# A change to a kernel

A Trainium2 kernel in Tile. Each change is traced through the code before it is run; then its result is given, and at the end why.

## The inputs

From the reference program:

~~~python
D_MODEL = 1024
BATCH = 1
SEQ = 512
DEPTH = 2
POOL_WINDOWS = (2, 4, 8, 16)
POOL_GROUPS = len(POOL_WINDOWS)
POOL_GROUP_DIM = D_MODEL // 8
POOL_DIM = POOL_GROUPS * POOL_GROUP_DIM
POOL_WMAX = max(POOL_WINDOWS)
HEAD_DIM = 64
N_Q_HEADS = D_MODEL // 128
N_KV_HEADS = 2
GQA_GROUP = N_Q_HEADS // N_KV_HEADS
ATTN_DIM = N_Q_HEADS * HEAD_DIM
KV_DIM = N_KV_HEADS * HEAD_DIM
WINDOW = 128
BLOCK = 128
ROPE_THETA = 500000.0
ROT_DIM = HEAD_DIM // 4
N_BRANCHES = 2
IN_DIM = POOL_DIM + ATTN_DIM + 2 * KV_DIM + N_BRANCHES * D_MODEL
D_FF = 2816
EPS = 1e-6
kernel_name = "hybrid_pool_swa_macaron"
_drawn_inputs = setup_inputs
def setup_inputs(seed: int = 0) -> dict:
    key = jax.random.key(seed)
    ks = jax.random.split(key, 17)
    f32 = jnp.float32
    def w(k, shape, fan_in):
        return jax.random.normal(k, shape, f32) * (fan_in ** -0.5)
    def gain(k, shape):
        return 1.0 + 0.05 * jax.random.normal(k, shape, f32)
    L = DEPTH
    return {
        "x": jax.random.normal(ks[0], (BATCH, SEQ, D_MODEL), f32),
        "ln_ffn1": gain(ks[1], (L, D_MODEL)),
        "w_ffn1_gu": w(ks[2], (L, D_MODEL, 2 * D_FF), D_MODEL),
        "w_ffn1_down": w(ks[3], (L, D_FF, D_MODEL), D_FF),
        "ln_mix": gain(ks[4], (L, D_MODEL)),
        "w_in": w(ks[5], (L, D_MODEL, IN_DIM), D_MODEL),
        "pool_w": w(ks[6], (L, POOL_GROUPS, POOL_GROUP_DIM, POOL_GROUP_DIM), POOL_GROUP_DIM),
        "pool_scale": 1.0 + 0.1 * jax.random.normal(ks[7], (L, POOL_DIM), f32),
        "w_pool_branch": w(ks[8], (L, POOL_DIM, D_MODEL), POOL_DIM),
        "q_norm": gain(ks[9], (L, HEAD_DIM)),
        "k_norm": gain(ks[10], (L, HEAD_DIM)),
        "sinks": 0.5 * jax.random.normal(ks[11], (L, N_Q_HEADS), f32),
        "w_attn_branch": w(ks[12], (L, ATTN_DIM, D_MODEL), ATTN_DIM),
        "w_out": w(ks[13], (L, D_MODEL, D_MODEL), D_MODEL),
        "ln_ffn2": gain(ks[14], (L, D_MODEL)),
        "w_ffn2_gu": w(ks[15], (L, D_MODEL, 2 * D_FF), D_MODEL),
        "w_ffn2_down": w(ks[16], (L, D_FF, D_MODEL), D_FF),
    }
def setup_inputs(seed=0):
    import zlib
    import numpy as np
    out = dict(_drawn_inputs(seed))
    spreads = {}
    factors = {'q_norm': 8.0, 'k_norm': 8.0, 'sinks': 49.945}
    for name, (base, spread) in spreads.items():
        noise = np.random.default_rng([zlib.crc32(name.encode()), seed]).standard_normal(out[name].shape)
        drawn = base * np.exp(spread * noise) if base else spread * noise
        out[name] = __import__('jax').numpy.asarray(drawn.astype(out[name].dtype))
    for name, factor in factors.items():
        out[name] = (out[name] * factor).astype(out[name].dtype)
    return out
~~~

## The kernel

This version passes the check below. Lines that stand in the diff are not repeated here, as marked.

~~~python
import numpy as np
import concourse.bass as bass
import concourse.tile as tile
from concourse import mybir
from concourse._compat import with_exitstack
F32 = mybir.dt.float32
F32R = mybir.dt.float32r
I32 = mybir.dt.int32
AF = mybir.ActivationFunctionType
ALU = mybir.AluOpType
AX = mybir.AxisListType
PSUM = bass.MemoryType.PSUM
P = 128
L = 2
S = 512
D = 1024
KT = D // P
FF = 2816
HALF = 11
NH = 2
NB = S // P
HQ = 8
HKV = 2
G = 4
HD = 64
# ... lines 26 to 38 stand in the diff
C_UT = C_LT + P
C_COS = C_UT + P
C_SIN = C_COS + NB * ROT
C_WC = C_SIN + NB * ROT
C_N = C_WC + 4 * 16
def _consts():
    c = np.zeros((P, C_N), np.float32)
    i = np.arange(P)
    c[:, C_ID:C_ID + P] = np.eye(P)
    c[:, C_LQ:C_LQ + P] = i[None, :] <= i[:, None]
    c[:, C_LT:C_LT + P] = i[:, None] <= i[None, :]
    c[:, C_UT:C_UT + P] = i[:, None] > i[None, :]
    inv = np.float32(500000.0) ** (-np.arange(0, ROT, 2, dtype=np.float32) / np.float32(ROT))
    ang = np.arange(S, dtype=np.float32)[:, None] * inv[None, :].astype(np.float32)
    cos, sin = np.cos(ang).astype(np.float32), np.sin(ang).astype(np.float32)
    cc = np.concatenate([cos, cos], 1).reshape(NB, P, ROT).transpose(1, 0, 2)
    ss = np.concatenate([-sin, sin], 1).reshape(NB, P, ROT).transpose(1, 0, 2)
    c[:, C_COS:C_COS + NB * ROT] = cc.reshape(P, -1)
    c[:, C_SIN:C_SIN + NB * ROT] = ss.reshape(P, -1)
    for g, w in enumerate(WIN):
        t = np.arange(16)
        c[:, C_WC + g * 16:C_WC + (g + 1) * 16] = (w / np.minimum(t + 1, w))[None, :]
    return c
class InOrder:
    def __init__(self, tc, engine):
        self.tc, self.engine = tc, engine
    def __getattr__(self, name):
        call = getattr(self.engine, name)
        return lambda *args, **kw: self.tc.keep_in_program_order(call(*args, **kw))
class Engines:
    def __init__(self, tc):
        nc = tc.nc
        self.tensor, self.vector, self.scalar, self.gpsimd, self.sync = (
            InOrder(tc, e) for e in (nc.tensor, nc.vector, nc.scalar, nc.gpsimd, nc.sync)
        )
@with_exitstack
# ... lines 75 to 81 stand in the diff
    vec = cp.tile([P, L, 3 * KT + 4], F32, name="vec")
    row = cp.tile([P, L, 2 * HD + HQ], F32, name="row")
    ones = cp.tile([P, P], F32, name="ones")
    x = xp.tile([P, KT, S], F32, name="x")
    nc.scalar.dma_start(out=vec, in_=vecs)
    nc.gpsimd.dma_start(out=row, in_=rows.rearrange("l n -> (l n)").partition_broadcast(P))
    nc.gpsimd.memset(ones, 1.0)
    nc.scalar.activation(out=sp.tile([P, 1], F32, name="warm"), in_=ones[:, 0:1], func=AF.Silu)
    ident = cst[:, C_ID:C_ID + P]
    def bc(ap, n, where=1):
        return ap.unsqueeze(where).broadcast_to([*ap.shape[:where], n, *ap.shape[where:]])
    def temp(name, dt=F32):
        return tp.tile([P, S], dt, name=name, tag="t")
    def split(hi, lo, src, scale=None):
        if scale is None:
            nc.scalar.copy(out=hi, in_=src)
            nc.vector.tensor_tensor(out=lo, in0=src, in1=hi.bitcast(F32), op=ALU.subtract)
        else:
            nc.scalar.activation(out=hi, in_=src, func=AF.Copy, scale=scale)
            nc.vector.scalar_tensor_tensor(
                out=lo, in0=src, scalar=scale, in1=hi.bitcast(F32), op0=ALU.mult, op1=ALU.subtract
            )
    class Weights:
        def __init__(self):
            self.plan, self.raw, self.done, self.at = [], [], [], 0
# ... lines 107 to 121 stand in the diff
                self.raw.append(wp.tile([P, CH], F32, name="raw"))
                nc.sync.dma_start(out=self.raw[-1][:, :n], in_=src)
        def new(self):
            self.done.append((wp.tile([P, CH], F32R, name="wh"), wp.tile([P, CH], F32R, name="wl")))
            return self.done[-1]
        def prep(self):
            c = len(self.done)
            if c < len(self.plan):
                wh, wl = self.new()
                n = self.plan[c][2]
                split(wh[:, :n], wl[:, :n], self.raw[c][:, :n])
                self.raw[c] = None
                self.load()
        def take(self, kind):
            c = self.at
            self.at += 1
            assert self.plan[c][0] == kind
            return self.done[c]
    W = Weights()
    def term(pt, i, n, wh, wl, ah, al):
# ... lines 142 to 156 stand in the diff
        t = sp.tile(list(v.shape), F32, name="rs_t%d" % v.shape[1])
        nc.vector.tensor_scalar(
            out=y.bitcast(I32), in0=v.bitcast(I32), scalar1=1, scalar2=None, op0=ALU.logical_shift_right
        )
        nc.vector.tensor_scalar(
            out=y.bitcast(I32), in0=y.bitcast(I32), scalar1=-1.0, scalar2=float(0x5F3759DF),
            op0=ALU.mult, op1=ALU.add,
        )
        for _ in range(3):
            nc.vector.tensor_tensor(out=t, in0=y, in1=y, op=ALU.mult)
            nc.vector.scalar_tensor_tensor(out=t, in0=t, scalar=-0.5, in1=v, op0=ALU.mult, op1=ALU.mult)
            nc.vector.scalar_tensor_tensor(out=y, in0=t, scalar=1.5, in1=y, op0=ALU.add, op1=ALU.mult)
    class Norm:
        def __init__(self, gain):
            self.gain = gain
            self.acc = None
        def split(self, k):
            if k == 0:
                self.h = xp.tile([P, KT, S], F32R, name="xgh")
                self.l = xp.tile([P, KT, S], F32R, name="xgl")
            split(self.h[:, k, :], self.l[:, k, :], x[:, k, :], scale=self.gain[:, k:k + 1])
        def square(self, k):
            if self.acc is None:
                self.acc = xp.tile([P, S], F32, name="ssq")
                nc.scalar.activation(out=self.acc, in_=x[:, k, :], func=AF.Square)
            else:
                sq = temp("sq")
                nc.scalar.activation(out=sq, in_=x[:, k, :], func=AF.Square)
                nc.vector.tensor_tensor(out=self.acc, in0=self.acc, in1=sq, op=ALU.add)
        def sums(self):
            pt = pa.tile([P, S], F32, name="pt_tp")
            for b in range(NB):
                nc.tensor.matmul(
                    pt[:, b:b + 1], self.acc[:, b * P:(b + 1) * P], ones[:, 0:1], start=True, stop=True
                )
            v = sp.tile([P, NB], F32, name="rs_v")
            nc.vector.tensor_scalar(
                out=v, in0=pt[:, :NB], scalar1=1.0 / D, scalar2=EPS, op0=ALU.mult, op1=ALU.add
            )
            self.rstd = xp.tile([P, NB], F32, name="rstd")
            rsqrt(self.rstd, v)
            self.diag = tp.tile([P, NB, P], F32, name="diag", tag="t")
            nc.vector.tensor_tensor(
                out=self.diag, in0=bc(ident, NB), in1=bc(self.rstd, P, 2), op=ALU.mult
            )
        def spread(self):
            pr = pa.tile([P, S], F32, name="pt_pv")
# ... lines 204 to 215 stand in the diff
        hid = {}
        def hidden(i, pg, pu):
            g, u = temp("g"), temp("u")
            nc.vector.tensor_tensor(out=g, in0=pg, in1=nm.R, op=ALU.mult)
            nc.scalar.activation(out=g, in_=g, func=AF.Silu)
            nc.vector.tensor_tensor(out=u, in0=pu, in1=nm.R, op=ALU.mult)
            nc.vector.tensor_tensor(out=u, in0=u, in1=g, op=ALU.mult)
            hid[i] = hp.tile([P, S], F32R, name=f"hh{i}"), hp.tile([P, S], F32R, name=f"hl{i}")
# ... lines 224 to 252 stand in the diff
                if h == NH - 1:
                    if nxt is not None:
                        nxt.split(m)
                        nxt.square(m)
                    if last:
                        nc.sync.dma_start(out=out[m * P:(m + 1) * P, :], in_=x[:, m, :])
                W.prep()
    @with_exitstack
    def mix(ctx, l, nm, nxt):
        mp = ctx.enter_context(tc.tile_pool(name="mp", bufs=1))
        rp = ctx.enter_context(tc.tile_pool(name="rp", bufs=RING))
        gains = row[:, l, 0:HD], row[:, l, HD:2 * HD]
        sinks = row[:, l, 2 * HD:]
        qs = [rp.tile([P, HQ, HD], F32, name="q", tag="r") for _ in range(NB)]
        wph, wpl = (rp.tile([P, 4 * P], F32R, name=n, tag="r") for n in ("wph", "wpl"))
        us = [rp.tile([P, S], F32, name="u", tag="r") for _ in WIN]
        kv = mp.tile([P, NB, 4, HD], F32, name="kv")
        qT = mp.tile([P, G, S], F32, name="qT")
        kT = mp.tile([P, S], F32, name="kT")
# ... lines 272 to 280 stand in the diff
                nx = temp("win")
                nc.vector.tensor_copy(out=nx[:, :step], in_=cur[:, :step])
                nc.vector.tensor_tensor(out=nx[:, step:], in0=cur[:, step:], in1=cur[:, :S - step], op=ALU.add)
                cur, step = nx, step * 2
            nc.vector.tensor_tensor(
                out=cur[:, 0:16], in0=cur[:, 0:16], in1=cst[:, C_WC + g * 16:C_WC + (g + 1) * 16], op=ALU.mult
            )
            d = temp("d")
            nc.vector.scalar_tensor_tensor(
                out=d, in0=cur, scalar=1.0 / w, in1=us[g], op0=ALU.mult, op1=ALU.subtract
            )
            dh, dl = temp("dh", F32R), temp("dl", F32R)
            split(dh, dl, d)
# ... lines 294 to 299 stand in the diff
            shape = [*z.shape[:-1], ROT]
            ra = sp.tile(shape, F32, name="ra", tag="ra")
            rb = sp.tile(shape, F32, name="rb", tag="rb")
            nc.vector.tensor_tensor(out=ra, in0=z[..., 0:ROT], in1=cos, op=ALU.mult)
# ... lines 304 to 310 stand in the diff
                nc.scalar.activation(out=sq, in_=qs[b], func=AF.Square)
                nc.vector.tensor_reduce(out=ss[:, b, 0:HQ], in_=sq, axis=AX.X, op=ALU.add)
            sq = tp.tile([P, NB, HKV, HD], F32, name="hsq", tag="t")
            nc.scalar.activation(out=sq, in_=kv[:, :, 0:HKV, :], func=AF.Square)
# ... lines 315 to 345 stand in the diff
            lo = max(b * P - P, 0)
            sc = pa.tile([P, G, 2 * P], F32, name="sc")
            for j in range(G):
                nc.tensor.matmul(
# ... lines 350 to 391 stand in the diff
            if b:
                nc.tensor.matmul(
                    pv[pr, :], kv[:, b - 1, 2 + h, :], p0.rearrange("p j t -> p (j t)"), start=True, stop=False
                )
# ... lines 396 to 513 stand in the diff
        nxt = Norm(gain(l, 1))
        ffn(nm, nxt, False)
        nm, nxt = nxt, Norm(gain(l, 2))
        mix(l, nm, nxt)
        nm, nxt = nxt, (Norm(gain(l + 1, 0)) if l + 1 < L else None)
        ffn(nm, nxt, l + 1 == L)
        nm = nxt
def _tiles(w):
    k, f = w.shape
    return w.reshape(k // P, P, f // P, P).transpose(2, 1, 0, 3)
def _pack(i):
    f32 = lambda a: np.asarray(a, dtype=np.float32)
    i = {k: f32(v) for k, v in i.items()}
    g = {}
    g["xT"] = np.ascontiguousarray(i["x"][0].T)
    g["consts"] = _consts()
    col = lambda v: v.reshape(-1, P).T
    g["vecs"] = np.ascontiguousarray(np.stack([
        np.concatenate([col(i["ln_ffn1"][l]), col(i["ln_mix"][l]), col(i["ln_ffn2"][l]), col(i["pool_scale"][l])], 1)
        for l in range(L)], 1))
    g["rows"] = np.stack([
        np.concatenate([i["q_norm"][l], i["k_norm"][l], i["sinks"][l]])
        for l in range(L)])
    gu, dn = [], []
    for l in range(L):
# ... lines 539 to 548 stand in the diff
        w = i["w_in"][l]
# ... lines 550 to 566 stand in the diff
    return {k: np.ascontiguousarray(v) for k, v in g.items()}
_ORDER = ["xT", "consts", "vecs", "rows", "w_gu", "w_dn", "w_qkv", "w_u", "w_pool", "w_gate", "w_br", "w_out"]
def kernel(**inputs):
    import concourse.bacc as bacc
    from concourse.bass_utils import run_bass_kernel_spmd
    arrays = _pack(inputs)
    nc = bacc.Bacc("TRN2", target_bir_lowering=False, num_devices=1)
    args = [
        nc.dram_tensor(f"in_{n}", arrays[n].shape, mybir.dt.from_np(arrays[n].dtype), kind="ExternalInput").ap()
        for n in _ORDER
    ]
    out = nc.dram_tensor("out_xT", (D, S), F32, kind="ExternalOutput").ap()
    with tile.TileContext(nc) as tc:
        trunk(tc, *args, out)
    r = run_bass_kernel_spmd(nc, [{f"in_{n}": arrays[n] for n in _ORDER}], core_ids=[0])
    return np.ascontiguousarray(r.results[0]["out_xT"].T)[None]
~~~

## The check

Each version is built for the chip and then run in the instruction-level simulator with its race detector on. The run must end, and the outputs must be finite and agree with the reference within bounds. A version can fail by a data race, a semaphore race, a deadlock, NaN or inf, wrong values, a read of memory that it has not written, or a refusal by the build. The simulator fills memory that was never written with NaN and refuses most reads of bytes that still belong to an earlier tile. Tile gives a tile its slot at its first write; tiles of one tag take their slots in the order in which the code first writes them, while other ready work may be reordered; a deadlock over slots is found when the kernel is built.

## Change 1, to the kernel above

~~~diff
--- before.py
+++ after.py
@@ -26,13 +26,16 @@
 ROT = 16
 EPS = 1e-6
 WIN = (2, 4, 8, 16)
-CH = 2048
+CH = 1024
+DN = (6, 5)
 NEG = -1e30
 TB = 6
 RING = 20
-HEADS = (0, 1, 2, 3)
-ATT = ((1, 2, 3, 4), (2, 3, 4, 5), (4, 5, 6, 7), (5, 6, 7, 8), (7, 8, 9, 10), (8, 9, 10, 11), (10, 11, 12, 13), (11, 12, 13, 14))
-POOL = ((0, 1), (3, 4), (6, 7), (9, 10))
+SPREAD = 2
+NORMS = (0,)
+HEADS = ((1, 4, 5), (2, 6, 7), (5, 8, 9), (7, 11, 12))
+ATT = tuple(tuple(6 + 3 * n + d for d in (0, 1, 2, 4, 5, 6, 7)) for n in range(8))
+POOL = ((-3, -2, -1), (-2, -1, 0), (8, 9, 10), (13, 14, 14))
 C_ID = 0
 C_LQ = C_ID + P
 C_LT = C_LQ + P
@@ -75,7 +78,7 @@
 def trunk(ctx, tc, xT, consts, vecs, rows, w_gu, w_dn, w_qkv, w_u, w_pool, w_gate, w_br, w_out, out):
     nc = Engines(tc)
     pool = lambda name, bufs, **kw: ctx.enter_context(tc.tile_pool(name=name, bufs=bufs, **kw))
-    cp, wp, xp = pool("cp", 1), pool("wp", 2), pool("xp", 1)
+    cp, wp, xp = pool("cp", 1), pool("wp", 3), pool("xp", 1)
     tp, sp = pool("tp", TB), pool("sp", 2)
     ps, pa = pool("ps", 4, space=PSUM), pool("pa", 1, space=PSUM)
     cst = cp.tile([P, C_N], F32, name="cst")
@@ -107,15 +110,20 @@
             for l in range(L):
                 for f in range(2):
                     if f == 1:
-                        self.plan += [("u", w_u[l, 0], CH)]
-                        self.plan += [("qkv", w_qkv[l, i], CH) for i in range(3)]
-                        self.plan += [("u", w_u[l, 1], CH)]
-                        self.plan += [("gate", w_gate[l, i], CH) for i in range(8)]
-                        self.plan += [("br", w_br[l, i], CH) for i in range(4)]
-                        self.plan += [("out", w_out[l, i], CH) for i in range(4)]
+                        self.plan += [("u", w_u[l, i], CH) for i in range(2)]
+                        self.plan += [("qkv", w_qkv[l, i], CH) for i in range(6)]
+                        self.plan += [("u", w_u[l, i], CH) for i in range(2, 4)]
+                        self.plan += [("gate", w_gate[l, i], CH) for i in range(2 * KT)]
+                        self.plan += [("br", w_br[l, i], CH) for i in range(KT)]
+                        self.plan += [("out", w_out[l, i], CH) for i in range(KT)]
                     for h in range(NH):
-                        self.plan += [("gu", w_gu[l, f, h * HALF + i], CH) for i in range(HALF)]
-                        self.plan += [("dn", w_dn[l, f, h, m], HALF * P) for m in range(KT)]
+                        for i in range(h * HALF, (h + 1) * HALF):
+                            self.plan += [("gu", w_gu[l, f, i, j], CH) for j in range(2)]
+                        for m in range(KT):
+                            a = 0
+                            for n in DN:
+                                self.plan.append(("dn", w_dn[l, f, h, m, :, a * P:(a + n) * P], n * P))
+                                a += n
         def load(self):
             if len(self.raw) < len(self.plan):
                 _, src, n = self.plan[len(self.raw)]
@@ -142,15 +150,14 @@
         nc.tensor.matmul(pt, wh, ah, start=i == 0, stop=False)
         nc.tensor.matmul(pt, wh, al, start=False, stop=False)
         nc.tensor.matmul(pt, wl, ah, start=False, stop=i == n - 1)
-    def gemm(pt, terms):
+    def gemm(pt, terms, hooks={}):
         for i, t in enumerate(terms):
-            term(pt, i, len(terms), *t)
-    def gemm2(p0, t0, p1, t1, hooks={}):
-        for i, (a, b) in enumerate(zip(t0, t1)):
             if i in hooks:
                 hooks[i]()
-            term(p0, i, len(t0), *a)
-            term(p1, i, len(t1), *b)
+            term(pt, i, len(terms), *t)
+    def pairs(w, acts, base=0):
+        cols = [slice((base + k) * P, (base + k + 1) * P) for k in range(len(acts))]
+        return [(w[0][:, c], w[1][:, c], *a) for c, a in zip(cols, acts)]
     def mm():
         return ps.tile([P, S], F32, name="mm")
     def rsqrt(y, v):
@@ -204,12 +211,8 @@
             nc.tensor.matmul(pr, ones, self.diag.rearrange("p b t -> p (b t)"), start=True, stop=True)
             self.R = xp.tile([P, S], F32, name="R")
             nc.scalar.copy(out=self.R, in_=pr)
-        def terms(self, wh, wl, base):
-            return [
-                (wh[:, base + k * P:base + (k + 1) * P], wl[:, base + k * P:base + (k + 1) * P],
-                 self.h[:, k, :], self.l[:, k, :])
-                for k in range(KT)
-            ]
+        def terms(self, w):
+            return pairs(w, [(self.h[:, k, :], self.l[:, k, :]) for k in range(KT)])
     @with_exitstack
     def ffn(ctx, nm, nxt, last):
         hp = ctx.enter_context(tc.tile_pool(name="hp", bufs=1))
@@ -224,29 +227,42 @@
             split(*hid[i], u)
         for h in range(NH):
             for i in range(HALF):
-                wh, wl = W.take("gu")
-                pg, pu = mm(), mm()
-                hooks = {}
-                if h == 0 and i == 0 and nm is not first:
-                    hooks = {6: nm.sums}
-                elif h == 0 and i == 1:
-                    hooks = {4: lambda: (nm.spread(), hidden(0, *late))}
-                gemm2(pg, nm.terms(wh, wl, 0), pu, nm.terms(wh, wl, D), hooks)
-                if h == 0 and i == 0:
-                    late = pg, pu
-                    if nm is first:
-                        for k in range(KT):
-                            nm.square(k)
-                        nm.sums()
+                pts = mm(), mm()
+                if nm is first and h == i == 0:
+                    both = [nm.terms(W.take("gu")) for _ in range(2)]
+                    for k in range(KT):
+                        for pt, t in zip(pts, both):
+                            term(pt, k, KT, *t[k])
+                    for k in range(KT):
+                        nm.square(k)
+                    nm.sums()
+                    W.prep()
+                    late = pts
+                elif h == i == 0:
+                    gemm(pts[0], nm.terms(W.take("gu")))
+                    nm.sums()
+                    W.prep()
+                    gemm(pts[1], nm.terms(W.take("gu")))
+                    late = pts
                 else:
-                    hidden(i, pg, pu)
+                    spread = {}
+                    if h == 0 and i == 1:
+                        spread = {SPREAD: lambda: (nm.spread(), hidden(0, *late))}
+                    gemm(pts[0], nm.terms(W.take("gu")), spread)
+                    W.prep()
+                    gemm(pts[1], nm.terms(W.take("gu")))
+                    hidden(i, *pts)
                 W.prep()
             for m in range(KT):
-                wh, wl = W.take("dn")
                 pd = mm()
-                gemm(pd, [
-                    (wh[:, i * P:(i + 1) * P], wl[:, i * P:(i + 1) * P], *hid[i]) for i in range(HALF)
-                ])
+                a = 0
+                for n in DN:
+                    w = W.take("dn")
+                    for k, t in enumerate(pairs(w, [hid[a + j] for j in range(n)])):
+                        term(pd, a + k, HALF, *t)
+                    a += n
+                    if a < HALF:
+                        W.prep()
                 nc.vector.scalar_tensor_tensor(
                     out=x[:, m, :], in0=pd, scalar=0.5, in1=x[:, m, :], op0=ALU.mult, op1=ALU.add
                 )
@@ -272,9 +288,8 @@
         ph, pl, ah, al = (mp.tile([P, 4, S], F32R, name=n) for n in ("ph", "pl", "ah", "al"))
         nsink = sp.tile([P, HQ], F32, name="nsink")
         nc.vector.tensor_scalar(out=nsink, in0=sinks, scalar1=-1.0, scalar2=None, op0=ALU.mult)
-        def pooled(i, pts):
-            for j in range(2):
-                nc.vector.tensor_tensor(out=us[2 * i + j], in0=pts[j], in1=nm.R, op=ALU.mult)
+        def pooled(i, pt):
+            nc.vector.tensor_tensor(out=us[i], in0=pt, in1=nm.R, op=ALU.mult)
         def window(g):
             w, cur, step = WIN[g], us[g], 1
             while step < w:
@@ -294,6 +309,7 @@
             yield
             pt = pa.tile([P, S], F32, name="pt_pv")
             gemm(pt, [(wph[:, g * P:(g + 1) * P], wpl[:, g * P:(g + 1) * P], dh, dl)])
+            yield
             split(ph[:, g, :], pl[:, g, :], pt, scale=vec[:, l, 3 * KT + g:3 * KT + g + 1])
             yield
         def rotate(z, n, cos, sin):
@@ -304,7 +320,8 @@
             nc.vector.tensor_tensor(out=rb[..., 0:8], in0=z[..., 8:16], in1=sin[..., 0:8], op=ALU.mult)
             nc.vector.tensor_tensor(out=rb[..., 8:16], in0=z[..., 0:8], in1=sin[..., 8:16], op=ALU.mult)
             nc.vector.tensor_tensor(out=z[..., 0:ROT], in0=ra, in1=rb, op=ALU.add)
-        def heads():
+        rs = mp.tile([P, NB, HQ + HKV], F32, name="hrs")
+        def norms():
             ss = sp.tile([P, NB, HQ + HKV], F32, name="hss")
             for b in range(NB):
                 sq = tp.tile([P, HQ, HD], F32, name="hsq", tag="t")
@@ -315,31 +332,32 @@
             nc.vector.tensor_reduce(out=ss[:, :, HQ:], in_=sq, axis=AX.X, op=ALU.add)
             flat = ss.rearrange("p b h -> p (b h)")
             nc.vector.tensor_scalar(out=flat, in0=flat, scalar1=1.0 / HD, scalar2=EPS, op0=ALU.mult, op1=ALU.add)
-            rs = sp.tile([P, NB, HQ + HKV], F32, name="hrs")
             rsqrt(rs.rearrange("p b h -> p (b h)"), flat)
-            for b in range(NB):
-                z, n = qs[b], HQ
-                nc.vector.tensor_tensor(out=z, in0=z, in1=bc(rs[:, b, 0:HQ], HD, 2), op=ALU.mult)
-                nc.vector.tensor_tensor(out=z, in0=z, in1=bc(gains[0], HQ), op=ALU.mult)
-                rotate(z, HQ, *(bc(cst[:, c + b * ROT:c + (b + 1) * ROT], HQ) for c in (C_COS, C_SIN)))
-                if b == 0:
-                    z = kv[:, :, 0:HKV, :]
-                    nc.vector.tensor_tensor(out=z, in0=z, in1=bc(rs[:, :, HQ:], HD, 3), op=ALU.mult)
-                    nc.vector.tensor_tensor(out=z, in0=z, in1=bc(bc(gains[1], HKV), NB), op=ALU.mult)
-                    rotate(z, HKV, *(
-                        bc(cst[:, c:c + NB * ROT].rearrange("p (b d) -> p b d", b=NB), HKV, 2) for c in (C_COS, C_SIN)
-                    ))
-                yield
-                sl = slice(b * P, (b + 1) * P)
-                pt = pa.tile([P, S], F32, name="pt_tp")
-                for j in range(G):
-                    nc.tensor.transpose(
-                        pt[:, j * P:(j + 1) * P], qs[b][:, 2 * j:2 * j + 2, :].rearrange("p h d -> p (h d)"), ident
-                    )
-                pk = pa.tile([P, S], F32, name="pt_pv")
-                nc.tensor.transpose(pk[:, :P], kv[:, b, 0:2, :].rearrange("p h d -> p (h d)"), ident)
-                nc.scalar.copy(out=kT[:, sl], in_=pk[:, :P])
-                nc.scalar.copy(out=qT[:, :, sl], in_=pt.rearrange("p (j t) -> p j t", j=G))
+            z = kv[:, :, 0:HKV, :]
+            nc.vector.tensor_tensor(out=z, in0=z, in1=bc(rs[:, :, HQ:], HD, 3), op=ALU.mult)
+            nc.vector.tensor_tensor(out=z, in0=z, in1=bc(bc(gains[1], HKV), NB), op=ALU.mult)
+            rotate(z, HKV, *(
+                bc(cst[:, c:c + NB * ROT].rearrange("p (b d) -> p b d", b=NB), HKV, 2) for c in (C_COS, C_SIN)
+            ))
+            nc.vector.tensor_scalar(out=rs, in0=rs, scalar1=HD ** -0.5, scalar2=None, op0=ALU.mult)
+            yield
+        def heads(b):
+            z = qs[b]
+            nc.vector.tensor_tensor(out=z, in0=z, in1=bc(gains[0], HQ), op=ALU.mult)
+            rotate(z, HQ, *(bc(cst[:, c + b * ROT:c + (b + 1) * ROT], HQ) for c in (C_COS, C_SIN)))
+            yield
+            sl = slice(b * P, (b + 1) * P)
+            pt = pa.tile([P, S], F32, name="pt_tp")
+            for j in range(G):
+                nc.tensor.transpose(
+                    pt[:, j * P:(j + 1) * P], z[:, 2 * j:2 * j + 2, :].rearrange("p h d -> p (h d)"), ident
+                )
+            pk = pa.tile([P, S], F32, name="pt_pv")
+            nc.tensor.transpose(pk[:, :P], kv[:, b, 0:2, :].rearrange("p h d -> p (h d)"), ident)
+            yield
+            nc.scalar.copy(out=kT[:, sl], in_=pk[:, :P])
+            nc.scalar.copy(out=qT[:, :, sl], in_=pt.rearrange("p (j t) -> p j t", j=G))
+            yield
         def attend(b, h):
             pr = slice(h * HD, (h + 1) * HD)
             hs = slice(h * G, (h + 1) * G)
@@ -350,42 +368,45 @@
                     sc[:, j, (0 if b else P):], qT[pr, j, b * P:(b + 1) * P], kT[pr, lo:(b + 1) * P],
                     start=True, stop=True,
                 )
-            s = tp.tile([P, G, P], F32, name="s", tag="t")
+            s = sp.tile([P, G, P], F32, name="s")
             if b:
                 nc.scalar.copy(out=s, in_=sc[:, :, 0:P])
             else:
                 nc.gpsimd.memset(s, NEG)
+            yield
             nc.vector.copy_predicated(
                 out=s, mask=bc(cst[:, C_LQ:C_LQ + P].bitcast(I32), G), data=sc[:, :, P:]
             )
             m = sp.tile([P, G], F32, name="m")
             nc.vector.tensor_reduce(out=m, in_=s, axis=AX.X, op=ALU.max)
             nm_ = sp.tile([P, G], F32, name="nm")
-            nc.vector.scalar_tensor_tensor(
-                out=nm_, in0=m, scalar=-0.125, in1=nsink[:, hs], op0=ALU.mult, op1=ALU.min
-            )
+            scale = rs[:, b, 0:HQ].rearrange("p (j h) -> p h j", h=HKV)[:, h, :]
+            nc.vector.scalar_tensor_tensor(out=nm_, in0=m, scalar=-1.0, in1=scale, op0=ALU.mult, op1=ALU.mult)
+            nc.vector.tensor_tensor(out=nm_, in0=nm_, in1=nsink[:, hs], op=ALU.min)
+            es = sp.tile([P, G], F32, name="es")
+            nc.vector.tensor_tensor(out=es, in0=nm_, in1=sinks[:, hs], op=ALU.add)
             den = sp.tile([P, G], F32, name="den")
             for j in range(G):
                 nc.scalar.activation(
-                    out=s[:, j, :], in_=s[:, j, :], func=AF.Exp, bias=nm_[:, j:j + 1], scale=0.125,
+                    out=s[:, j, :], in_=s[:, j, :], func=AF.Exp, bias=nm_[:, j:j + 1], scale=scale[:, j:j + 1],
                     accum_out=den[:, j:j + 1],
                 )
-            es = sp.tile([P, G], F32, name="es")
-            nc.vector.tensor_tensor(out=es, in0=nm_, in1=sinks[:, hs], op=ALU.add)
             nc.scalar.activation(out=es, in_=es, func=AF.Exp)
             yield
             nc.vector.tensor_tensor(out=den, in0=den, in1=es, op=ALU.add)
             nc.vector.reciprocal(out=den, in_=den)
-            nc.vector.tensor_tensor(out=s, in0=s, in1=bc(den, P, 2), op=ALU.mult)
+            for j in range(G):
+                nc.scalar.activation(out=s[:, j, :], in_=s[:, j, :], func=AF.Copy, scale=den[:, j:j + 1])
             yield
             pt = pa.tile([P, S], F32, name="pt_tp")
             for j in range(G):
                 nc.tensor.transpose(pt[:, j * P:(j + 1) * P], s[:, j, :], ident)
             pt = pt.rearrange("p (j t) -> p j t", j=G)
-            p1 = tp.tile([P, G, P], F32, name="p1", tag="t")
+            yield
+            p1 = mp.tile([P, G, P], F32, name="p1")
             nc.vector.tensor_tensor(out=p1, in0=pt, in1=bc(cst[:, C_LT:C_LT + P], G), op=ALU.mult)
             if b:
-                p0 = tp.tile([P, G, P], F32, name="p0", tag="t")
+                p0 = mp.tile([P, G, P], F32, name="p0")
                 nc.vector.tensor_tensor(out=p0, in0=pt, in1=bc(cst[:, C_UT:C_UT + P], G), op=ALU.mult)
             yield
             pv = pa.tile([P, S], F32, name="pt_pv")
@@ -396,118 +417,111 @@
             nc.tensor.matmul(
                 pv[pr, :], kv[:, b, 2 + h, :], p1.rearrange("p j t -> p (j t)"), start=b == 0, stop=True
             )
+            yield
             sl = slice(b * P, (b + 1) * P)
             split(ah[pr, :, sl], al[pr, :, sl], pv[pr, :].rearrange("p (j t) -> p j t", j=G))
+            yield
+        work = [norms(), *(heads(b) for b in range(NB)), *(window(g) for g in range(len(WIN))),
+                *(attend(n // HKV, n % HKV) for n in range(NB * HKV))]
+        beside = {}
+        for g, at in zip(work, [NORMS, *HEADS, *POOL, *ATT]):
+            for t in at:
+                beside.setdefault(t, []).append(g)
         def side(t):
-            for g, steps in list(beside.get(t, ())):
-                for _ in range(steps):
-                    next(g, None)
-        wh, wl = W.take("u")
-        p0, p1 = mm(), mm()
-        gemm2(p0, nm.terms(wh, wl, 0), p1, nm.terms(wh, wl, D), {6: nm.sums})
-        W.prep()
-        late = p0, p1
-        for base in (-1, 0, 4):
-            wh, wl = W.take("qkv")
-            pts = mm(), mm()
-            for b in range(NB):
-                pt = pts[b // 2][:, (b % 2) * 256:(b % 2 + 1) * 256]
-                sl = slice(b * P, (b + 1) * P)
-                gemm(pt, [
-                    (nm.h[:, k, sl], nm.l[:, k, sl], wh[:, k * 256:(k + 1) * 256], wl[:, k * 256:(k + 1) * 256])
-                    for k in range(KT)
-                ])
-                if base < 0 and b == 1:
-                    nm.spread()
-                    pooled(0, late)
+            for g in beside.pop(t, ()):
+                next(g)
+        def tile_of(kind, t, evac):
+            pt = mm()
+            gemm(pt, nm.terms(W.take(kind)), {KT // 2: lambda: side(2 * t)})
+            evac(pt)
+            W.prep()
+            side(2 * t + 1)
+        late = []
+        for i in range(2):
+            late.append(mm())
+            gemm(late[i], nm.terms(W.take("u")))
+            if i == 0:
+                nm.sums()
+            W.prep()
+        for base, n in ((-1, 2), (0, 2), (4, 2)):
+            sc = pa.tile([P, G, 2 * P], F32, name="sc")
+            pts = mm()[:, :256], mm()[:, :256], sc[:, 0, :], sc[:, 2, :]
+            for c in range(n):
+                w = W.take("qkv")
+                for b in range(NB):
+                    for k in range(4):
+                        kt, rows, cols = 4 * c + k, slice(b * P, (b + 1) * P), slice(k * 256, (k + 1) * 256)
+                        term(pts[b], kt, KT, nm.h[:, kt, rows], nm.l[:, kt, rows], w[0][:, cols], w[1][:, cols])
+                    if base < 0 and c == 0 and b == 1:
+                        nm.spread()
+                        for i in range(2):
+                            pooled(i, late[i])
+                if c == 0:
+                    W.prep()
+                if base < 0 and c == 0:
+                    praw = temp("praw")
+                    nc.sync.dma_start(out=praw, in_=w_pool[l])
             for b in range(NB):
                 nc.scalar.activation(
                     out=(kv[:, b] if base < 0 else qs[b][:, base:base + 4, :]).rearrange("p h d -> p (h d)"),
-                    in_=pts[b // 2][:, (b % 2) * 256:(b % 2 + 1) * 256], func=AF.Copy, scale=nm.rstd[:, b:b + 1],
+                    in_=pts[b], func=AF.Copy, scale=nm.rstd[:, b:b + 1],
                 )
             W.prep()
             if base < 0:
-                praw = temp("praw")
-                nc.sync.dma_start(out=praw, in_=w_pool[l])
                 split(wph, wpl, praw)
-        wh, wl = W.take("u")
-        p0, p1 = mm(), mm()
-        gemm2(p0, nm.terms(wh, wl, 0), p1, nm.terms(wh, wl, D))
-        hd = heads()
-        next(hd)
-        pooled(1, (p0, p1))
-        W.prep()
-        at = [attend(n // HKV, n % HKV) for n in range(NB * HKV)]
-        wd = [window(g) for g in range(len(WIN))]
-        beside = {}
-        for g, plan in [(hd, HEADS), *zip(at, ATT), *zip(wd, POOL)]:
-            for t in plan:
-                beside.setdefault(t, []).append((g, 1))
+            side(base // 4 - 2)
         z = []
-        for i in range(8):
-            wh, wl = W.take("gate")
-            for j in range(2):
-                pt = mm()
-                gemm(pt, nm.terms(wh, wl, j * D))
-                z.append(rp.tile([P, S], F32, name="z", tag="r"))
-                nc.vector.tensor_tensor(out=z[-1], in0=pt, in1=nm.R, op=ALU.mult)
-                if j == 1:
-                    W.prep()
-                side(2 * i + j)
+        for i in range(2):
+            tile_of("u", i, lambda pt: pooled(2 + i, pt))
+        for i in range(2 * KT):
+            z.append(rp.tile([P, S], F32, name="z", tag="r"))
+            tile_of(
+                "gate", 2 + i, lambda pt: nc.vector.tensor_tensor(out=z[-1], in0=pt, in1=nm.R, op=ALU.mult)
+            )
+        assert not beside
         y = []
-        for i in range(4):
-            wh, wl = W.take("br")
-            for j in range(2):
-                m = 2 * i + j
-                pts = mm(), mm()
-                for which, (pt, th, tl) in enumerate(((pts[0], ph, pl), (pts[1], ah, al))):
-                    base = (j * 2 + which) * 4 * P
-                    gemm(pt, [
-                        (wh[:, base + k * P:base + (k + 1) * P], wl[:, base + k * P:base + (k + 1) * P],
-                         th[:, k, :], tl[:, k, :])
-                        for k in range(4)
-                    ])
-                for k in (2 * m, 2 * m + 1):
-                    nc.scalar.activation(out=z[k], in_=z[k], func=AF.Sigmoid)
-                t0, t1 = temp("g"), temp("u")
-                nc.vector.tensor_tensor(out=t0, in0=pts[0], in1=z[2 * m], op=ALU.mult)
-                nc.vector.tensor_tensor(out=t1, in0=pts[1], in1=z[2 * m + 1], op=ALU.mult)
-                nc.vector.tensor_tensor(out=t1, in0=t1, in1=t0, op=ALU.add)
-                y.append((rp.tile([P, S], F32R, name="yh", tag="r"), rp.tile([P, S], F32R, name="yl", tag="r")))
-                split(*y[-1], t1)
+        for m in range(KT):
+            w = W.take("br")
+            pts = mm(), mm()
+            for i, (th, tl) in enumerate(((ph, pl), (ah, al))):
+                gemm(pts[i], pairs(w, [(th[:, k, :], tl[:, k, :]) for k in range(4)], 4 * i))
+            for k in (2 * m, 2 * m + 1):
+                nc.scalar.activation(out=z[k], in_=z[k], func=AF.Sigmoid)
+            t0, t1 = temp("g"), temp("u")
+            nc.vector.tensor_tensor(out=t0, in0=pts[0], in1=z[2 * m], op=ALU.mult)
+            nc.vector.tensor_tensor(out=t1, in0=pts[1], in1=z[2 * m + 1], op=ALU.mult)
+            nc.vector.tensor_tensor(out=t1, in0=t1, in1=t0, op=ALU.add)
+            y.append((rp.tile([P, S], F32R, name="yh", tag="r"), rp.tile([P, S], F32R, name="yl", tag="r")))
+            split(*y[-1], t1)
             W.prep()
-        for i in range(4):
-            wh, wl = W.take("out")
-            pts = mm(), mm()
-            t = [[
-                (wh[:, j * D + k * P:j * D + (k + 1) * P], wl[:, j * D + k * P:j * D + (k + 1) * P], *y[k])
-                for k in range(KT)
-            ] for j in range(2)]
-            gemm2(pts[0], t[0], pts[1], t[1])
-            for j in range(2):
-                m = 2 * i + j
-                nc.vector.tensor_tensor(out=x[:, m, :], in0=pts[j], in1=x[:, m, :], op=ALU.add)
-                nxt.split(m)
-                nxt.square(m)
+        for m in range(KT):
+            pt = mm()
+            gemm(pt, pairs(W.take("out"), y))
+            nc.vector.tensor_tensor(out=x[:, m, :], in0=pt, in1=x[:, m, :], op=ALU.add)
+            nxt.split(m)
+            nxt.square(m)
             W.prep()
     gain = lambda l, i: vec[:, l, i * KT:(i + 1) * KT]
     nm = first = Norm(gain(0, 0))
-    raw = wp.tile([P, CH], F32, name="raw")
-    W.raw.append(raw)
-    cut = lambda t, p: t.rearrange("p (j k f) -> p j k f", j=2, k=KT)[:, :, 2 * p:2 * p + 2, :]
+    raw = [wp.tile([P, CH], F32, name="raw") for _ in range(2)]
+    W.raw += raw
+    cut = lambda t, p: t[:, 2 * p * P:2 * (p + 1) * P]
     for k in range(KT):
         nc.sync.dma_start(out=x[:, k, :], in_=xT[k * P:(k + 1) * P, :])
         if k % 2 == 0:
-            nc.sync.dma_start(out=cut(raw, k // 2), in_=cut(W.plan[0][1], k // 2))
+            for c in range(2):
+                nc.sync.dma_start(out=cut(raw[c], k // 2), in_=cut(W.plan[c][1], k // 2))
     W.load()
     nc.scalar.dma_start(out=cst, in_=consts)
-    wh, wl = W.new()
+    new = [W.new() for _ in range(2)]
     for k in range(KT):
         nm.split(k)
         if k % 2 == 0:
-            h_, l_, r_ = (cut(t, k // 2) for t in (wh, wl, raw))
-            nc.vector.tensor_copy(out=h_, in_=r_)
-            nc.vector.tensor_tensor(out=l_, in0=r_, in1=h_.bitcast(F32), op=ALU.subtract)
+            for c in range(2):
+                h_, l_, r_ = (cut(t, k // 2) for t in (*new[c], raw[c]))
+                nc.vector.tensor_copy(out=h_, in_=r_)
+                nc.vector.tensor_tensor(out=l_, in0=r_, in1=h_.bitcast(F32), op=ALU.subtract)
+    W.load()
     W.load()
     W.prep()
     for l in range(L):
@@ -539,10 +553,10 @@
         for f in ("ffn1", "ffn2"):
             w = _tiles(i[f"w_{f}_gu"][l])
             n = FF // P
-            gu.append(np.stack([w[:n], w[n:]], 2).reshape(n, P, CH))
+            gu.append(np.stack([w[:n], w[n:]], 1).reshape(n, 2, P, CH))
             d = _tiles(i[f"w_{f}_down"][l])
             dn.append(d.reshape(KT, P, NH, HALF * P).transpose(2, 0, 1, 3))
-    g["w_gu"] = np.stack(gu).reshape(L, 2, FF // P, P, CH)
+    g["w_gu"] = np.stack(gu).reshape(L, 2, FF // P, 2, P, CH)
     g["w_dn"] = np.stack(dn).reshape(L, 2, NH, KT, P, HALF * P)
     qkv, u, gate, br, wo = [], [], [], [], []
     for l in range(L):
@@ -550,17 +564,15 @@
         wu, wq, wkv, wg = w[:, :512], w[:, 512:1024], w[:, 1024:1280], w[:, 1280:]
         wq = wq.reshape(D, HKV, G, HD).transpose(0, 2, 1, 3).reshape(D, 512)
         qkv.append(np.stack([
-            a.reshape(KT, P, 256).transpose(1, 0, 2).reshape(P, CH) for a in (wkv, wq[:, :256], wq[:, 256:])]))
-        u.append(_tiles(wu).reshape(2, 2, P, D).transpose(0, 2, 1, 3).reshape(2, P, CH))
+            a.reshape(2, 4, P, 256).transpose(0, 2, 1, 3).reshape(2, P, CH) for a in (wkv, wq[:, :256], wq[:, 256:])]).reshape(6, P, CH))
+        u.append(_tiles(wu).reshape(4, P, CH))
         t = _tiles(wg).reshape(2, KT, P, D)
-        gate.append(t.transpose(1, 2, 0, 3).reshape(KT, P, CH))
+        gate.append(t.transpose(1, 0, 2, 3).reshape(2 * KT, P, CH))
         a = _tiles(i["w_pool_branch"][l]).reshape(KT, P, 512)
         b = i["w_attn_branch"][l].reshape(HKV, G, HD, D).transpose(1, 0, 2, 3).reshape(512, D)
         b = _tiles(b).reshape(KT, P, 512)
-        t = np.stack([a, b], 2).reshape(4, 2, P, 2 * 512)
-        br.append(t.transpose(0, 2, 1, 3).reshape(4, P, CH))
-        t = _tiles(i["w_out"][l]).reshape(4, 2, P, D)
-        wo.append(t.transpose(0, 2, 1, 3).reshape(4, P, CH))
+        br.append(np.concatenate([a, b], 2))
+        wo.append(_tiles(i["w_out"][l]).reshape(KT, P, CH))
     g["w_qkv"], g["w_u"], g["w_gate"] = np.stack(qkv), np.stack(u), np.stack(gate)
     g["w_pool"] = i["pool_w"].transpose(0, 2, 1, 3).reshape(L, P, 4 * P)
     g["w_br"], g["w_out"] = np.stack(br), np.stack(wo)
~~~

### Trace

1. Hunks in diff order.
 - Constants: `CH` becomes 1024, `DN = (6, 5)`, and there are new step tables.
 - `wp` goes to 3 buffers.
 - `Weights.plan` uses finer chunks.
 - `gemm` takes hooks; `pairs` replaces the inline slices.
 - `ffn`: one chunk per PSUM tile, with `dn` in two pieces.
 - `mix`: `pooled` handles one tile; `window` gets a third yield; `norms`/`heads(b)` are split and `rs` moves to `mp`.
 - `attend`: `s` goes to `sp`, `p1`/`p0` to `mp`, rstd is folded into the Exp scale, and there are seven steps.
 - qkv: accumulators in two `mm` tiles plus `sc`.
 - The gate, br and out loops, the start-up loads and the packing are rewritten.

2. Packing against use.
 - gu: `np.stack([w[:n], w[n:]], 1)` gives (22, 2, P, 1024), read as `w_gu[l, f, i, j]`; j=0 is gate and j=1 is up, as `hidden(i, *pts)` wants.
 - dn: 11·128 columns are cut at 768. `pairs` uses local columns 0..5, then 0..4, with `hid[a + j]`. `term(pd, a + k, HALF, …)` starts at 0 and stops at 10.
 - qkv: row (c, k, p) of `reshape(2, 4, P, 256)` is contraction tile 4c+k, equal to `kt = 4 * c + k`; the outer reshape to 6 keeps (matrix, c).
 - gate: index 2m+which matches `z[2 * m]` and `z[2 * m + 1]`.
 - br: `concatenate([a, b], 2)` puts pool in columns 0..511 and attention next, matching `4 * i`.
 - u and out are plain 1024-wide tiles. The shapes agree.

3. Weight counts. At start two `new()` calls, then `prep` makes chunk 2: `done`=3, and `raw` reaches 6 entries. First FFN tile: takes 0 and 1, then two preps make chunks 3 and 4, which reuse slots 0 and 1 after their matmuls. Trip i=1: take 2, prep 5 (slot of 2), take 3, prep 6. A dn trip takes two and preps two (`if a < HALF: W.prep()` plus the final one). A qkv trip takes two, with a prep at c=0 and one after the evacuation. `tile_of`, br and out do one each. So chunk j+3 is always prepared after the gemm of chunk j is written, with three slots. The plan order u0,u1, six qkv, u2,u3, 16 gate, 8 br, 8 out is the take order. Raw tiles 3 and 4 wait only for the start-up splits written before their loads.

4. Are the step tables exact? `side` keys are -3,-2,-1 from `base // 4 - 2`, then 0..35 from 18 `tile_of` calls. Yields: norms 1, heads 3, window 3, attend 7; the table lengths are 1, 3, 3, 7. The last attend key is 6+21+7=34. `next(g)` never meets an exhausted generator, and `assert not beside` holds.

5. Producer before consumer. `us[0]` and `us[1]` are written at c=0, b=1, before key -3; `wph` is split before `side(-3)`. Window 2 starts at key 8, after `pooled(2)` at t=0, and window 3 at 13. Norms at 0 read all `qs` and `kv`, already evacuated. Heads finish at 5, 7, 9, 12; attends for blocks 0..3 start at 6, 12, 18, 24. All are served in time.

6. `pt_tp`, one slot. Heads write→read: 4→5, 6→7, 8→9, 11→12. Attend n: 10+3n→11+3n. At key 11 the list order puts `heads(3)` (transposes into `pt_tp`) before attend 0's `p1`/`p0` reads of the earlier tile. Can this lock? TensorE waits for the release; the release needs VectorE's two multiplies. Ahead of them on VectorE stand the evacuation of tile t=5 and the prep subtract, both needing only gemm t=5, which precedes the waiting transposes. `p1`'s input was transposed at key 10. No edge returns to `heads(3)`, so there is a stall and no cycle. Attend 1 writes at 13, after the read at 12.

7. `pt_pv`, one slot. Window 0: -2→-1; window 1: -1→0, written after window 0's read in list order. Heads as above; window 2: 9→10, following heads(2)'s read at 9. Attend 0: 12→13, following heads(3)'s read at 12. Window 3 does both at 14, since 14 is listed twice; attend 1 is 15→16. The spread tile is read at once.

8. PSUM banks. `mm` 4, `pt_tp` 1, `pt_pv` 1, `sc` 4096 B = 2: eight in all. In qkv four groups stay open across c. The Trainium skill's PSUM page says a `first_mm` clears the whole bank's bits on the quadrants it writes, so two open groups sharing a bank, each with its own `first_mm` as `term` gives here, would lose sums. `mm()` tiles are separate banks, and `sc[:, 0, :]` and `sc[:, 2, :]` begin at bytes 0 and 2048. Distinct banks, so the sums survive. Late tiles plus two qkv `mm` tiles fill four; `pooled` frees the former before base 0. Attend n reads `sc` last at 7+3n; the next write is 9+3n.

9. SBUF lifetimes. `s` in `sp` (2): n lives 6+3n to 10+3n, and n+2 writes at 12+3n. `den`, `es`, `nm` are shorter. `p1`/`p0`: 11+3n→12+3n, next write 14+3n. Tag `t`: between yields only `dh`, `dl` stay live, and at most one window holds them as its successor begins. Ring `r`: 10 early tiles leave 10 for z; z[10] comes after key 24, with all early tiles dead by 14. At y trip m, 16-2m z and 2m+2 y make 18 of 20. Space: `wp` drops from 49152 to 36864 B, while `s`, `p1`, `p0` add 8192 at most. It shrinks.

10. Attention arithmetic. q is no longer multiplied by its rstd; gain and rotation are linear, so the score carries a factor per row and head. `rs` is used for k first, then scaled by `HD ** -0.5`, in program order. Does the head index match? Packed q is (j, h), so `"p (j h) -> p h j"`[:, h, :] gives head j·2+h; `sinks[:, hs]` keeps the original order, h·4+j. The factor is positive, so the max commutes: `nm_` = min(-m·scale, -sink). -1e30 times a factor of order 0.1 still makes Exp zero. `es` = exp(sink+nm_), as before. Both arguments stay ≤ about 0. The pointer scale `[P,1]` is a legal ACTIVATE operand by the skill's ScalarE page; den normalising by Copy with a pointer scale likewise.

11. Names. `rows` becomes local to `mix`, where only `row` is otherwise used. `sc`, `z`, `pt` inside the generators are their own locals. The lambdas run immediately, so `i` and `z[-1]` bind correctly. In the start-up, four `cut` slices of 256 cover all 1024 columns of both raw tiles. In `ffn`, `late` is set before i=1's hook; `hidden(0, *late)` at term 2 frees two `mm` tiles before i=2.

12. Weighing. No missing producer, index slip or slot cycle was found. The riskiest access is `heads(3)` taking `pt_tp` at key 11 ahead of attend 0's read; it is closed by `p1` depending only on transposes already issued at key 10 and on work written before the waiting transposes. What remains is how the builder treats that inversion. The forecast is a pass.

Verdict before the run: it passes the check (chance of passing: 86 in 100).

### Result

The version passed the check.

## Why change 1 passed

A near version deadlocked:

~~~text
DeadlockException: Deadlock detected!
Tile pt_pv_3590 (needed by I-3591, InstMatmult from kernel.py::70) is waiting for a slot of tag 'pt_pv' (without tag= or offset=, a tile's tag is its name) of pool 'pa' (bufs=1); all of that tag's slots are held by pt_pv_3586.
Tile raw_3653 (needed by I-3654, InstDMACopy from kernel.py::70) is waiting for a slot of tag 'raw' (without tag= or offset=, a tile's tag is its name) of pool 'wp' (bufs=3); all of that tag's slots are held by raw_3444, raw_3503, raw_3584.
If the tiles on a line above must be live at the same time, raise bufs= for their tag or give some of them another tag.
  line 594, in kernel: with tile.TileContext(nc) as tc:
~~~

From that version to this one:

~~~diff
--- before.py
+++ after.py
@@ -36,5 +36,5 @@
 HEADS = ((1, 4, 5), (2, 6, 7), (5, 8, 9), (7, 11, 12))
 ATT = tuple(tuple(6 + 3 * n + d for d in (0, 1, 2, 4, 5, 6, 7)) for n in range(8))
-POOL = ((-3, -2, -1), (-2, -1, 0), (8, 9, 10), (14, 15, 16))
+POOL = ((-3, -2, -1), (-2, -1, 0), (8, 9, 10), (13, 14, 14))
 C_ID = 0
 C_LQ = C_ID + P
@@ -445,15 +445,12 @@
             W.prep()
         for base, n in ((-1, 2), (0, 2), (4, 2)):
-            pts = mm(), mm()
+            sc = pa.tile([P, G, 2 * P], F32, name="sc")
+            pts = mm()[:, :256], mm()[:, :256], sc[:, 0, :], sc[:, 2, :]
             for c in range(n):
                 w = W.take("qkv")
                 for b in range(NB):
-                    pt = pts[b // 2][:, (b % 2) * 256:(b % 2 + 1) * 256]
                     for k in range(4):
                         kt, rows, cols = 4 * c + k, slice(b * P, (b + 1) * P), slice(k * 256, (k + 1) * 256)
-                        ah_, al_, wh, wl = nm.h[:, kt, rows], nm.l[:, kt, rows], w[0][:, cols], w[1][:, cols]
-                        nc.tensor.matmul(pt, ah_, wh, start=kt == 0 and b % 2 == 0, stop=False)
-                        nc.tensor.matmul(pt, ah_, wl, start=False, stop=False)
-                        nc.tensor.matmul(pt, al_, wh, start=False, stop=kt == KT - 1)
+                        term(pts[b], kt, KT, nm.h[:, kt, rows], nm.l[:, kt, rows], w[0][:, cols], w[1][:, cols])
                     if base < 0 and c == 0 and b == 1:
                         nm.spread()
@@ -468,5 +465,5 @@
                 nc.scalar.activation(
                     out=(kv[:, b] if base < 0 else qs[b][:, base:base + 4, :]).rearrange("p h d -> p (h d)"),
-                    in_=pts[b // 2][:, (b % 2) * 256:(b % 2 + 1) * 256], func=AF.Copy, scale=nm.rstd[:, b:b + 1],
+                    in_=pts[b], func=AF.Copy, scale=nm.rstd[:, b:b + 1],
                 )
             W.prep()
~~~

The fragile place is `pt_pv` in `pa`, which has one slot. In the near version `POOL` gave window 3 the keys 14, 15, 16, so its gemm wrote `pt_pv` at 15 and its `split` read it at 16. Attend 1 has keys 9, 10, 11, 13, 14, 15, 16 and writes its own `pt_pv` at 15, after window 3 in list order.

That matmul waits for window 3's tile; likely these are pt_pv_3590 and pt_pv_3586, since the message does not name the generators. Attend 3 also starts at 15. Its `sc` matmuls queue behind the stuck matmul, and its `nc.scalar.copy(out=s, in_=sc[:, :, 0:P])` needs them. Window 3's releasing `split` starts with a ScalarE copy queued behind that one. `keep_in_program_order` closes the cycle. The `raw` line is the consequence: later preps cannot run, so no raw slot is freed.

`POOL = (..., (13, 14, 14))` writes and reads at 14, before either matmul of key 15, and after attend 0's read at 13. The deciding rule comes from the code and the message: one slot, in-order engines, and no second write may stand before a release that depends on what follows it. The qkv accumulator lines play no part in this message.

On a chip. No chip run of this version is shown, and a pass in the simulator leaves that open.

The trace in hindsight. The forecast was right. Step 7 decided it: "Window 3 does both at 14, since 14 is listed twice; attend 1 is 15→16" is the true reason, though it does not trace the ScalarE cycle that this prevents. Step 6 asks the right kind of question but about `pt_tp`, and it has a false clause: "both needing only gemm t=5". The prep subtract also needs `nc.scalar.copy` of the raw chunk and its load. The list of work ahead also omits attend 1's second stage at key 10. Its "p1/p0 reads" and "VectorE's two multiplies" are false for attend 0 as well: there b is 0, so `if b:` skips `p0` and the `p1` multiply alone reads the `pt_tp` tile. All the work ahead of it is written before the waiting transposes, so the conclusion of step 6 stands. The result settles its doubt about how the builder treats that inversion. Step 10's "factor of order 0.1" is an estimate. The recounted keys, banks, ring tiles and bytes agree.

To carry over. When generators interleaved by a step table share a one-slot PSUM tag on in-order engines, list each write and releasing read by key; if another write falls between them, follow every engine's queue ahead of the release, ScalarE included.
